# A change to a kernel

A Trainium2 kernel in raw Bass. Each change is traced through the code before it is run; then its result is given, and at the end why.

## The inputs

From the reference program:

~~~python
D_MODEL = 1024
BATCH = 1
SEQ = 1024
DEPTH = 2
N_MIXERS = 2
RMS_EPS = 1e-6
SB_HEADS = 8
SB_HEAD_DIM = D_MODEL // SB_HEADS
SB_WIDTH = SB_HEADS * SB_HEAD_DIM
Q_BLOCK = 128
HG_HEAD_K = 128
HG_HEADS = D_MODEL // HG_HEAD_K
HG_HEAD_V = D_MODEL // HG_HEADS
HG_KEY_WIDTH = HG_HEADS * HG_HEAD_K
HG_VALUE_WIDTH = HG_HEADS * HG_HEAD_V
CHUNK = 64
kernel_name = "hybrid_stickbreaking_hgrn2_trunk"
_drawn_inputs = setup_inputs
def setup_inputs(seed: int = 0) -> dict:
    key = jax.random.key(seed)
    ks = jax.random.split(key, 12)
    n_a = (DEPTH + 1) // 2
    n_b = DEPTH // 2
    def normal(k, shape, scale):
        return jax.random.normal(k, shape, jnp.float32) * scale
    return {
        "x": normal(ks[0], (BATCH, SEQ, D_MODEL), 1.0),
        "sb_norm": 1.0 + normal(ks[1], (n_a, D_MODEL), 0.02),
        "sb_w_in": normal(ks[2], (n_a, D_MODEL, 4 * SB_WIDTH), D_MODEL ** -0.5),
        "sb_q_gain": 1.0 + normal(ks[3], (n_a, SB_HEAD_DIM), 0.02),
        "sb_k_gain": 1.0 + normal(ks[4], (n_a, SB_HEAD_DIM), 0.02),
        "sb_w_out": normal(ks[5], (n_a, SB_WIDTH, D_MODEL), SB_WIDTH ** -0.5),
        "hg_norm": 1.0 + normal(ks[6], (n_b, D_MODEL), 0.02),
        "hg_w_in": normal(ks[7], (n_b, D_MODEL, 2 * HG_KEY_WIDTH + 2 * HG_VALUE_WIDTH), D_MODEL ** -0.5),
        "hg_o_gain": 1.0 + normal(ks[8], (n_b, HG_HEAD_V), 0.02),
        "hg_w_out": normal(ks[9], (n_b, HG_VALUE_WIDTH, D_MODEL), HG_VALUE_WIDTH ** -0.5),
        "hg_lb_logits": normal(ks[10], (DEPTH, HG_KEY_WIDTH), 0.1),
    }
def setup_inputs(seed=0):
    import zlib
    import numpy as np
    out = dict(_drawn_inputs(seed))
    spreads = {}
    factors = {'sb_norm': 4.118,
     'sb_q_gain': 8.0,
     'sb_k_gain': 8.0,
     'hg_norm': 3.879,
     'hg_o_gain': 5.51,
     'hg_lb_logits': 8.0}
    for name, (base, spread) in spreads.items():
        noise = np.random.default_rng([zlib.crc32(name.encode()), seed]).standard_normal(out[name].shape)
        drawn = base * np.exp(spread * noise) if base else spread * noise
        out[name] = __import__('jax').numpy.asarray(drawn.astype(out[name].dtype))
    for name, factor in factors.items():
        out[name] = (out[name] * factor).astype(out[name].dtype)
    return out
~~~

## The kernel

This version passes the check below. Parts that the changes do not touch are left out, as marked.

~~~python
from contextlib import ExitStack
import concourse.bass as bass
from concourse import mybir
ALU = mybir.AluOpType
ACT = mybir.ActivationFunctionType
AX = mybir.AxisListType
F32 = mybir.dt.float32
F32R = mybir.dt.float32r
I32 = mybir.dt.int32
P = 128
D_MODEL = 1024
SEQ = 1024
KT = D_MODEL // P
TILES = SEQ // P
HEADS = D_MODEL // P
# ... lines 16 to 23 left out
def build_trunk(nc, x, sb_norm, sb_w_in, sb_q_gain, sb_k_gain, sb_w_out,
                hg_norm, hg_w_in, hg_o_gain, hg_w_out, hg_lb_logits, out):
    x = x.rearrange("b s d -> (b s) d")
    out = out.rearrange("b s d -> (b s) d")
    mixed = nc.dram_tensor("mixed_scratch", (2, HEADS, P, SEQ), F32).ap()
    h1 = nc.dram_tensor("h1_scratch", (SEQ, D_MODEL), F32).ap()
    w_out_hi = nc.dram_tensor("w_out_hi_scratch", (2, D_MODEL, D_MODEL), F32).ap()
    w_out_lo = nc.dram_tensor("w_out_lo_scratch", (2, D_MODEL, D_MODEL), F32).ap()
    with ExitStack() as ctx:
        def sb(name, shape, dt=F32, into=ctx):
            return into.enter_context(nc.sbuf_tensor(name, shape, dt))
# ... lines 35 to 46 left out
            "lower": sb("lower", [P, HEADS]),
            "one_minus_lower": sb("one_minus_lower", [P, HEADS]),
        }
        stage = [sb(f"stage{i}", [P, KT, P]) for i in range(4)]
        m_in = [sb(f"m_in{i}", [P, HEADS, P]) for i in range(2)]
        def link(tag):
            def sem(name):
                return ctx.enter_context(nc.semaphore(f"{tag}_{name}"))
            return {"w_raw_loaded": [sem(f"w_raw_loaded{i}") for i in range(2)],
                    "w_hi_made": sem("w_hi_made"),
                    "w_lo_made": sem("w_lo_made"),
                    "w_parts_stored": [sem(f"w_parts_stored{i}") for i in range(2)],
                    "rows_free": sem("rows_free"),
                    "row_loaded": [sem(f"row_loaded{r}") for r in range(HEADS)],
                    "stored": sem("mixed_stored"),
                    "m_loaded": [sem(f"m_loaded{i}") for i in range(2)],
                    "head_loaded": sem("head_loaded"),
                    "r_loaded": [sem(f"r_loaded{i}") for i in range(2)],
                    "last_hi_ready": sem("last_hi_ready"),
                    "last_ready": sem("last_ready"),
                    "m_hi_ready": sem("m_hi_ready"),
                    "m_ready": sem("m_ready")}
        links = [link("l0"), link("l1")]
        p_proj = [ctx.enter_context(nc.psum_tensor(f"p_proj{i}", [P, 4, P], F32)) for i in range(2)]
        p_pair = [ctx.enter_context(nc.psum_tensor(f"p_pair{i}", [P, 4, P], F32)) for i in range(2)]
        hg_w = {name: [ctx.enter_context(nc.semaphore(f"g_{name}{i}")) for i in range(4)]
                for name in ("w_loaded", "w_hi_ready", "w_ready")}
        hg_w["proj_done"] = ctx.enter_context(nc.semaphore("g_proj_done"))
        with ExitStack() as first_layer:
            ut_hi = sb("ut_hi", [P, KT, SEQ], F32R, first_layer)
            ut_lo = sb("ut_lo", [P, KT, SEQ], F32R, first_layer)
            w_qkv_hi = sb("w_qkv_hi", [P, KT, 3, P], F32R, first_layer)
            w_qkv_lo = sb("w_qkv_lo", [P, KT, 3, P], F32R, first_layer)
            w_gate_hi = sb("w_gate_hi", [P, KT, P], F32R, first_layer)
            w_gate_lo = sb("w_gate_lo", [P, KT, P], F32R, first_layer)
            parts = {"hi": [w_qkv_hi[:, :, i, :] for i in range(3)], "lo": [w_qkv_lo[:, :, i, :] for i in range(3)],
                     "last_hi": w_gate_hi[:, :, :], "last_lo": w_gate_lo[:, :, :]}
            small_inputs = {"q_gain": sb_q_gain, "k_gain": sb_k_gain, "o_gain": hg_o_gain, "logits": hg_lb_logits}
            build_attention(nc, consts, small_inputs, x, sb_norm, stage, m_in, links[0], sb_w_in,
                            (sb_w_out[0], w_out_hi[0], w_out_lo[0]),
                            ut_hi, ut_lo, w_qkv_hi, w_qkv_lo, w_gate_hi, w_gate_lo, parts, p_proj, p_pair, mixed[0])
            next_hi = ctx.enter_context(nc.sbuf_tensor("next_hi", [P, KT, SEQ], F32R, side="right"))
            next_lo = ctx.enter_context(nc.sbuf_tensor("next_lo", [P, KT, SEQ], F32R, side="right"))
            w_qf_hi = ctx.enter_context(nc.sbuf_tensor("w_qf_hi", [P, KT, 2, P], F32R, side="right"))
            w_qf_lo = ctx.enter_context(nc.sbuf_tensor("w_qf_lo", [P, KT, 2, P], F32R, side="right"))
            build_output_projection(nc, "l0", consts, stage, m_in, links[0], mixed[0], ut_hi, ut_lo, x, h1,
                                    parts, p_proj, p_pair,
# ... lines 94 to 96 left out
        parts = {"hi": [w_qf_hi[:, :, 0, :], w_qf_hi[:, :, 1, :], w_ig_hi[:, :, 1, :]],
                 "lo": [w_qf_lo[:, :, 0, :], w_qf_lo[:, :, 1, :], w_ig_lo[:, :, 1, :]],
                 "last_hi": w_ig_hi[:, :, 0, :], "last_lo": w_ig_lo[:, :, 0, :]}
# ... lines 100 to 127 left out
def load_mixed_early(sp, m_in, mixed, link, k):
    if k < 2:
        sp.wait_ge(link["stored"], 16 * EARLY)
        load_mixed(sp, m_in, mixed, k, slice(0, EARLY)).then_inc(link["m_loaded"][k], 16)
    elif k == 2:
        sp.wait_ge(link["stored"], 16 * (HEADS - 1))
        for i in range(2):
            load_mixed(sp, m_in, mixed, i, slice(EARLY, EARLY + 1)).then_inc(link["head_loaded"], 16)
    else:
        sp.wait_ge(link["m_ready"], 3)
        for i in range(2):
            load_mixed(sp, m_in, mixed, 2 + i, slice(0, HEADS - 1)).then_inc(link["m_loaded"][i], 16)
def load_first_residuals(sp, stage, residual, link):
    for i in range(2):
        sp.dma_start(flat(stage[2 + i]), residual[i * P:(i + 1) * P, :]).then_inc(link["r_loaded"][i], 16)
def multiply_row(pe, banks, parts, tile, w_hi, w_lo, link, h):
    pe.wait_ge(link["m_ready"], tile + 1 if h < EARLY else 3)
    pe.wait_ge(link["row_loaded"][h], 32)
    for half in range(2):
        cols = slice(half * HALF, (half + 1) * HALF)
        matmul_exact(pe, banks[half][:, :, :].rearrange("p a b -> p (a b)"), parts["hi"][tile][:, h, :],
                     parts["lo"][tile][:, h, :], w_hi[:, h, cols], w_lo[:, h, cols], h == 0, False)
# ... lines 150 to 173 left out
def load_columns(sp, stage, w_in, h, p):
    columns = w_in[0, :, bass.ds(p * D_MODEL + h * P, P)]
    return sp.dma_start(stage[p][:, :, :], columns.rearrange("(k p) c -> p k c", p=P))
# ... lines 177 to 183 left out
def load_raw_half(sp, m_in, w_out, link, group, j):
    i, cols = split_rows(j)
    if j >= 2:
        sp.wait_ge(link["w_parts_stored"][i], group * 64 + 32)
    rows = w_out[0][bass.ds((group * 2 + j // 2) * P, P), cols]
    sp.dma_start(flat(m_in[0])[:, cols], rows).then_inc(link["w_raw_loaded"][i], 16)
# ... lines 190 to 199 left out
def store_half(sp, m_in, w_out, link, group, j):
    i, cols = split_rows(j)
    sp.wait_ge(link["w_lo_made"], group * 4 + j + 1)
    for part in range(2):
        sp.dma_start(w_out[1 + part][bass.ds((group * 2 + j // 2) * P, P), cols],
                     flat(m_in[1 - part])[:, cols]).then_inc(link["w_parts_stored"][i], 16)
def split_and_store(sp, m_in, w_out, link, group):
    load_raw_half(sp, m_in, w_out, link, group, 0)
    load_raw_half(sp, m_in, w_out, link, group, 1)
    store_half(sp, m_in, w_out, link, group, 0)
    load_raw_half(sp, m_in, w_out, link, group, 2)
    store_half(sp, m_in, w_out, link, group, 1)
    load_raw_half(sp, m_in, w_out, link, group, 3)
    store_half(sp, m_in, w_out, link, group, 2)
    store_half(sp, m_in, w_out, link, group, 3)
    for i in range(2):
        sp.wait_ge(link["w_parts_stored"][i], group * 64 + 64)
def load_w_out(sp, w_hi, w_lo, w_out, link, r):
    for part, dst in ((1, w_hi), (2, w_lo)):
        sp.dma_start(dst[:, r, :].bitcast(F32), w_out[part][r * P:(r + 1) * P, :]).then_inc(link["row_loaded"][r], 16)
def load_mixed(sp, m_in, mixed, i, heads):
    return sp.dma_start(m_in[i % 2][:, heads, :],
                        mixed[heads, :, i * P:(i + 1) * P].rearrange("h p t -> p h t"))
def build_attention(nc, c, small_inputs, x, gain, stage, m_in, link, w_in, w_out, ut_hi, ut_lo,
                    w_qkv_hi, w_qkv_lo, w_gate_hi, w_gate_lo, parts, p_proj, p_pair, mixed):
    Z_UNITS = [1, 1, 1, 1, 2, 2, 2, 2]
    ENDS = [sum(Z_UNITS[:i + 1]) for i in range(TILES)]
    UNITS = ENDS[-1]
    NAT, GATE = TILES, 2
    def unit_blocks(i, u):
        if i == 4:
            return (slice(0, 3), slice(3, 5))[u]
        return slice(4 * u, min(4 * u + 4, i + 1))
# ... lines 233 to 241 stand in the diff
                           3: [("scores", 0, 5)],
                           4: [("scores", 0, 6)],
                           5: [("scores", 0, 7)],
# ... lines 245 to 257 left out
    LAST = {"before": {0: [("scores", 0, 7), ("row", 0, 0), ("row", 0, 1), ("outputs", 0, 2), ("mixed", 0, 2),
                           ("turn", 0, 6), ("row", 0, 2), ("head7", 0, 0), ("row", 0, 3), ("row", 0, 4), ("turn", 0, 7),
                           ("row", 0, 5), ("outputs", 0, 3), ("head7", 0, 1), ("mixed", 0, 3),
                           ("row", 0, 6)] +
                          [("row", 1, r) for r in range(HEADS - 1)]},
# ... lines 263 to 269 stand in the diff
        def psum(name, shape):
            return ctx.enter_context(nc.psum_tensor("a_" + name, shape, F32))
        def sem(name):
            return ctx.enter_context(nc.semaphore("a_" + name))
# ... lines 274 to 282 left out
        kt_lo = [sb(f"kt_lo{b}", [P, SEQ], F32R) for b in range(2)]
        v_hi = [sb(f"v_hi{b}", [P, TILES, P], F32R) for b in range(2)]
        v_lo = [sb(f"v_lo{b}", [P, TILES, P], F32R) for b in range(2)]
# ... lines 286 to 293 stand in the diff
        x_squares = m_in[0][:, :, :].rearrange("p a b -> p (a b)")
# ... lines 295 to 301 left out
        p_o = psum("p_o", [P, 2, P])
        w_loaded = [sem(f"w_loaded{p}") for p in range(4)]
        w_hi_ready = [sem(f"w_hi_ready{p}") for p in range(4)]
        w_ready = [sem(f"w_ready{p}") for p in range(4)]
# ... lines 306 to 321 left out
        z_done = sem("z_done")
# ... lines 323 to 328 stand in the diff
        o_done = sem("o_done")
# ... lines 330 to 378 left out
        def known_first(h):
# ... lines 380 to 385 stand in the diff
            def load_out(r):
                if r < KT - 1:
                    sp.wait_ge(link["rows_free"], r + 1)
                else:
                    sp.wait_ge(proj_done, USES * HEADS)
                load_w_out(sp, ut_hi, ut_lo, w_out, link, r)
            def load(h, p):
# ... lines 393 to 398 stand in the diff
                             gated[b][:, :]).then_inc(o_stored, 16)
# ... lines 400 to 405 left out
            for p in range(3):
                load_half_columns(sp, stage, w_in, 0, p, 0).then_inc(w_loaded[p], 16)
            load_x(1)
            for p in range(3):
                load_half_columns(sp, stage, w_in, 0, p, 1).then_inc(second_loaded, 16)
# ... lines 411 to 423 left out
            for layer in range(2):
# ... lines 425 to 441 stand in the diff
            store(HEADS - 2, 0)
            for p in (2, 3):
                sp.wait_ge(w_ready[p], HEADS)
# ... lines 445 to 451 left out
        def _(act):
            def split_hi(h, p):
                if not known_first(h):
                    act.wait_ge(proj_done, USES * (h - 1) + (NAT if p < 3 else USES))
# ... lines 456 to 461 stand in the diff
                else:
                    act.wait_ge(second_loaded, 16 * 3)
                act.activation(w_qkv_hi[:, 4 * u:4 * u + 4, p, :], stage[p][:, 4 * u:4 * u + 4, :],
                               ACT.Copy).then_inc((first_hi_ready, w_hi_ready[p])[u], 1)
# ... lines 466 to 473 left out
            def stream_hi(i, halves=range(2)):
                for half in halves:
                    use = 2 * i + half
                    act.wait_ge(x_turned, use + 1)
                    act.activation(ut_hi[:, 4 * half:4 * half + 4, i * P:(i + 1) * P],
                                   p_z[use % 3][:, :].rearrange("p (a b) -> p a b", a=4),
                                   ACT.Copy).then_inc(ut_hi_ready, 1)
            def sigmoids(h, b, i):
                for u in range(Z_UNITS[i]):
                    blocks = unit_blocks(i, u)
                    width = (blocks.stop - blocks.start) * P
                    unit = ENDS[i] - Z_UNITS[i] + u
# ... lines 486 to 495 stand in the diff
                    act.activation(beta[i % 2][:, cols], p_z[unit % 3][:, 0:width], ACT.Sigmoid,
                                   scale=inv_rms[b][i][:, 0:1]).then_inc(sigmoids_ready, 1)
            def attend(h, b, plan, when, i):
                for what, d, tile in plan[when].get(i, []):
                    head, half = of_head(h, b, d)
                    if what == "scores":
                        sigmoids(head, half, tile)
                    elif what == "turn":
# ... lines 504 to 513 stand in the diff
                act.activation(parts["last_hi"][:, 4 * part:4 * part + 4, :],
                               gated[b][:, part * HALF:(part + 1) * HALF].rearrange("p (a b) -> p a b", b=P),
# ... lines 516 to 527 stand in the diff
                    act.wait_ge(o_stored, 16 * (n - 1))
                act.activation(gated[nb][:, t * HALF:(t + 1) * HALF], p_wide[i % 2],
                               ACT.Sigmoid).then_inc(gate_sigmoid, 1)
            def step(h, b, plan, projects):
                n, nb = h + 1, 1 - b
                for i in range(USES):
# ... lines 534 to 541 left out
                    if projects and i >= 3 and i % 2 == 1:
                        m = (i - 3) // 2
                        act.wait_ge(qk_turned, PAIRS * n + m + 1)
                        if known_first(n) and m == 0:
                            act.wait_ge(dve_made, 1)
                        if not (isinstance(n, int) and n < 2):
                            act.wait_ge(z_done, UNITS * (n - 1))
                        bank = turn_bank(plan, ("qk", m))
                        cols = slice(2 * m * P, (2 * m + 2) * P)
                        act.activation(qt_hi[nb][:, cols], bank[:, 0:2, :].rearrange("p a b -> p (a b)"),
# ... lines 552 to 557 stand in the diff
                        if t >= 4 or not known_first(n):
                            act.wait_ge(qk_turned, PAIRS * n + (t - 4) // 2 + 1)
                            act.wait_ge(v_ready, NAT * n + t - 3)
                        act.activation(raw[t % 4][:, :, :],
                                       p_proj[i % 2][:, 0:3, :],
                                       ACT.Copy).then_inc(raw_ready, 1)
                    if projects and i == 3:
                        split_hi(n, 3)
# ... lines 566 to 571 stand in the diff
                    if known_first(n) and i == NAT:
                        act.wait_ge(dve_made, 2)
                        act.activation(c["lower"][:, :], c["logit_gap"][:, :], ACT.Sigmoid)
                        act.activation(c["one_minus_lower"][:, :], c["logit_gap"][:, :], ACT.Sigmoid,
# ... lines 576 to 581 stand in the diff
            split_hi_half(0, 0)
            split_hi_half(1, 0)
# ... lines 584 to 591 left out
        def _(dve):
            def split_lo(h, p):
                if not known_first(h):
                    dve.wait_ge(proj_done, USES * (h - 1) + (NAT if p < 3 else USES))
# ... lines 596 to 619 left out
            def stream_lo(i, halves=range(2)):
                for half in halves:
                    use = 2 * i + half
                    dve.wait_ge(ut_hi_ready, use + 1)
                    part = (slice(None), slice(4 * half, 4 * half + 4), slice(i * P, (i + 1) * P))
                    dve.tensor_tensor(ut_lo[part], p_z[use % 3][:, :].rearrange("p (a b) -> p a b", a=4),
                                      ut_hi[part].bitcast(F32), ALU.subtract).then_inc(ut_ready, 1)
            def weigh(h, i):
                width = (i + 1) * P
                if known_first(h) and i == 0:
                    dve.wait_ge(pool_made, 8)
                dve.wait_ge(sigmoids_ready, UNITS * h + ENDS[i])
                chain = skip[i % 2][:, 0:width + 1][:, ::-1]
                dve.tensor_tensor_scan(chain, chain, diagonal[:, SEQ - width:SEQ + 1][:, ::-1], 0.0, ALU.mult,
                                       ALU.add).then_inc(scan_done, 1)
# ... lines 635 to 640 stand in the diff
                    order = [("turn", 1, 4), ("turn", 1, 5), ("scores", 1, 6)]
                for what, d, tile in order:
# ... lines 643 to 648 stand in the diff
                        split_mixed_lo(dve, m_in, parts, link, tile)
                    elif what == "head7":
                        last_head_lo(half, tile)
                    elif what == "turn":
                        for u in range(Z_UNITS[tile]):
                            event = w_event(plan, d, ENDS[tile] - Z_UNITS[tile] + u)
                            split_weights(head, tile, u, turn_bank(plan, event))
            def last_head_lo(b, part):
                dve.wait_ge(link["last_hi_ready"], part + 1)
                dve.tensor_tensor(parts["last_lo"][:, 4 * part:4 * part + 4, :],
# ... lines 659 to 671 stand in the diff
                dve.wait_ge(gate_ready, GATE * h + g // 2 + 1)
                cols = slice(2 * g * P, (2 * g + 2) * P)
# ... lines 674 to 681 left out
            def step(h, b, plan, projects):
                n, nb = h + 1, 1 - b
                for i in range(USES):
# ... lines 685 to 693 left out
                    if known_first(n) and i == NAT:
# ... lines 695 to 697 left out
                        dve.tensor_tensor(c["logit_gap"][:, :], c["logits"][:, 1, :], c["logits"][:, 0, :],
                                          ALU.subtract).then_inc(dve_made, 1)
                    attend(h, b, plan, "before", i)
                    if projects and i >= 3 and i % 2 == 1:
                        m = (i - 3) // 2
                        dve.wait_ge(qk_hi_ready, PAIRS * n + m + 1)
                        if not (isinstance(n, int) and n < 2):
                            dve.wait_ge(z_done, UNITS * (n - 1))
                        bank = turn_bank(plan, ("qk", m))
                        cols = slice(2 * m * P, (2 * m + 2) * P)
                        dve.tensor_tensor(qt_lo[nb][:, cols], bank[:, 0:2, :].rearrange("p a b -> p (a b)"),
                                          qt_hi[nb][:, cols].bitcast(F32), ALU.subtract)
                        dve.scalar_tensor_tensor(out=kt_lo[nb][:, cols],
# ... lines 711 to 716 stand in the diff
                        if t >= 2 or not known_first(n):
# ... lines 718 to 720 left out
                        for part in range(2):
                            dve.tensor_tensor_reduce(squares[part][:, :], raw[t % 4][:, part, :],
                                                     raw[t % 4][:, part, :], 1.0, 0.0, ALU.mult, ALU.add,
                                                     sum_sq[t % 2][:, part:part + 1]).then_inc(sums_ready, 1)
                        if not (isinstance(n, int) and n < 2):
                            dve.wait_ge(o_done, PAIRS * (n - 1))
                        dve.tensor_copy(v_hi[nb][:, t, :], raw[t % 4][:, 2, :]).then_inc(v_hi_ready, 1)
                        dve.wait_ge(v_hi_ready, NAT * n + t + 1)
                        dve.tensor_tensor(v_lo[nb][:, t, :], raw[t % 4][:, 2, :], v_hi[nb][:, t, :].bitcast(F32),
                                          ALU.subtract).then_inc(v_ready, 1)
# ... lines 731 to 753 left out
        def _(pool):
# ... lines 755 to 775 left out
            def step(h, b, plan, projects):
# ... lines 777 to 779 left out
                for i in range(NAT):
# ... lines 781 to 799 left out
                    if i >= 4 or not known_first(n):
                        pool.wait_ge(qk_turned, PAIRS * n + (i - 4) // 2 + 1)
# ... lines 802 to 805 left out
        def _(pe):
            def bank_is_read(h, plan, event):
                events = turns_of(plan)
                at = events[event]
                if plan is LAST:
                    h = h - 1
# ... lines 812 to 818 stand in the diff
                if before[0] == "w":
                    pe.wait_ge(wt_ready, UNITS * (h if before[1] == 0 else h + 1) + before[2] + 1)
                else:
                    pe.wait_ge(qk_ready, PAIRS * (h + 1) + before[1] + 1)
# ... lines 823 to 836 left out
            def turn_qk(h, m, plan):
# ... lines 838 to 840 left out
                bank = turn_bank(plan, ("qk", m))
# ... lines 842 to 845 left out
            def scores(h, b, i):
# ... lines 847 to 863 left out
            def turn_weights(h, plan, d, j):
                pe.wait_ge(weights_ready, TILES * of_head(h, 0, d)[0] + j + 1)
                for u in range(Z_UNITS[j]):
                    event = w_event(plan, d, ENDS[j] - Z_UNITS[j] + u)
                    bank_is_read(h, plan, event)
                    blocks = unit_blocks(j, u)
# ... lines 870 to 873 left out
            def attend(h, b, plan, when, i):
                for what, d, tile in plan[when].get(i, []):
                    head, half = of_head(h, b, d)
                    if what == "scores":
                        scores(head, half, tile)
                    elif what == "outputs":
                        outputs(head, half, tile)
                    elif what == "turn":
                        turn_weights(h, plan, d, tile)
                    elif what == "row":
                        if tile == 0 and d == 0:
                            pe.wait_ge(gate_ready, GATE * HEADS)
                        if tile == 0 and d == 1:
                            pe.wait_ge(sigmoids_ready, UNITS * HEADS)
                        multiply_row(pe, (p_proj, p_pair)[d], parts, d, ut_hi, ut_lo, link, tile)
            def outputs(h, b, g):
                pe.wait_ge(wt_ready, UNITS * h + ENDS[2 * g + 1])
# ... lines 891 to 900 stand in the diff
            def project_first():
                bank = p_proj[0][:, 0:3, :].rearrange("p a b -> p (a b)")
# ... lines 903 to 926 left out
            def step(h, b, plan, projects):
                n, nb = h + 1, 1 - b
                for i in range(USES):
# ... lines 930 to 932 left out
                    if projects:
                        kind, t = projection(plan, i)
                        if i >= 2:
                            before, which = projection(plan, i - 2)
# ... lines 937 to 945 left out
                        if i == 0:
                            for p in range(3):
                                pe.wait_ge(w_ready[p], n + 1)
                        if (kind, t) == ("gate", 0):
                            pe.wait_ge(w_ready[3], n + 1)
                        if known_first(n) and i < TILES:
                            pe.wait_ge(ut_ready, 2 * i + 1)
                        for kt in range(KT):
                            if known_first(n) and i < TILES and kt == KT // 2:
                                pe.wait_ge(ut_ready, 2 * i + 2)
                            if i >= 3 and i % 2 == 1 and kt == (KT - 2 if plan is SQUEEZED and i == 9 else 2):
# ... lines 957 to 962 stand in the diff
                                                    ut_hi[:, kt, rows], ut_lo[:, kt, rows],
                                                    w_qkv_hi[:, kt, :, :].rearrange("p a b -> p (a b)"),
                                                    w_qkv_lo[:, kt, :, :].rearrange("p a b -> p (a b)"),
                                                    kt == 0, kt == KT - 1)
                            else:
                                cols = slice(t * HALF, (t + 1) * HALF)
                                last = matmul_exact(pe, p_wide[i % 2], w_gate_hi[:, kt, :],
                                                    w_gate_lo[:, kt, :], ut_hi[:, kt, cols], ut_lo[:, kt, cols],
                                                    kt == 0, kt == KT - 1)
# ... lines 972 to 978 stand in the diff
            keep_running(6)
# ... lines 980 to 982 left out
def build_output_projection(nc, tag, c, stage, m_in, link, mixed, w_hi, w_lo, residual, dst,
# ... lines 984 to 987 left out
    if next_weights is not None:
        w_in, w, w_qf_hi, w_qf_lo = next_weights
    with ExitStack() as ctx:
        def sb(name, shape, dt=F32):
            return ctx.enter_context(nc.sbuf_tensor(f"{tag}_{name}", shape, dt))
        def sem(name):
            return ctx.enter_context(nc.semaphore(f"{tag}_{name}"))
# ... lines 995 to 1149 left out
        def _(pe):
# ... lines 1151 to 1169 left out
            def project_first_half(p, until):
                if ahead[p] == 0:
                    pe.wait_ge(lo_ready, TILES)
                    pe.wait_ge(w["w_ready"][p], 1)
                    pe.wait_ge(h_ready, 2 * (TILES - 2) + p + 1)
                for kt in range(ahead[p], until):
                    last = matmul_exact(pe, p_y[p], w_qf_hi[:, kt, p, :], w_qf_lo[:, kt, p, :],
                                        ut_hi[:, kt, 0:HALF], ut_lo[:, kt, 0:HALF], kt == 0, kt == KT - 1)
                ahead[p] = until
                if until == KT:
                    last.then_inc(w["proj_done"], 1)
            pe.wait_ge(link["row_loaded"][HEADS - 1], 32)
            pe.wait_ge(link["last_ready"], 2)
            for i in range(2):
                for half in range(2):
                    product(i, half, [HEADS - 1]).then_inc(y_done, 1)
            for i in range(2, TILES):
# ... lines 1187 to 1198 left out
def build_hgrn(nc, c, stage, m_in, link, w, w_in, w_out, ut_hi, ut_lo,
               w_qf_hi, w_qf_lo, w_ig_hi, w_ig_lo, parts, p_proj, p_pair, mixed, residual):
    L = len(LEVELS)
    MASKED = L - 1
    SPLIT_AT = [3, 4, 6, 7]
    HALVES = SEQ // 2
    USES = 8
    BLOCK = 32
    PARTIALS = SEQ // BLOCK
    with ExitStack() as ctx:
        def sb(name, shape, dt=F32):
            return ctx.enter_context(nc.sbuf_tensor("g_" + name, shape, dt))
        def psum(name, shape):
            return ctx.enter_context(nc.psum_tensor("g_" + name, shape, F32))
        def sem(name):
            return ctx.enter_context(nc.semaphore("g_" + name))
# ... lines 1215 to 1224 left out
        scores = [rows[:, :].rearrange("p (m t) -> p m t", m=TILES) for rows in score_rows]
# ... lines 1226 to 1246 left out
        w_loaded, w_hi_ready, w_ready = w["w_loaded"], w["w_hi_ready"], w["w_ready"]
# ... lines 1248 to 1269 left out
        o_done = sem("o_done")
# ... lines 1271 to 1299 left out
        def known_first(h):
            return isinstance(h, int) and h <= 0
# ... lines 1302 to 1320 left out
            def load(h, p):
                if not known_first(h):
                    sp.wait_ge(w_ready[p], h)
                load_columns(sp, stage, w_in, h, p).then_inc(w_loaded[p], 16)
# ... lines 1325 to 1936 left out
~~~

## The check

Each version is built for the chip and then run in the instruction-level simulator with its race detector on. The run must end, and the outputs must be finite and agree with the reference within bounds. A version can fail by a data race, a semaphore race, a deadlock, NaN or inf, wrong values, a read of memory that it has not written, or a refusal by the build. The simulator fills memory that was never written with NaN and refuses most reads of bytes that still belong to an earlier tile. The race detector takes semaphore waits and drains, with what follows from them, as order. Queue order serves between TensorE's matmuls and transposes, except in the row-tile case below; on another engine it does not order a compute instruction's write after an earlier compute instruction's read, whatever the distance. It also counts as data races, when nothing orders them, two engines on one PSUM bank and 32-partition quadrant, reads included; two matmuls from different row tiles of one tiling mode into one bank and quadrant; and two Pool instructions in which different Q7 cores both read or both write the same 16 partitions, the cores being counted from each operand's start partition. A wait on an engine's compute instruction covers its earlier compute instructions. Most reads of SBUF or PSUM bytes last written under another tensor's name are refused, padding included.

## Change 1, to the kernel above

~~~diff
--- before.py
+++ after.py
@@ -233,9 +233,9 @@
     USES = NAT + GATE
     PAIRS = TILES // 2
     FIRST = {"before": {}, "after": {}}
-    PLAIN = {"before": {i: [("scores", 0, i)] for i in range(TILES)},
-             "after": {i: ([("outputs", 0, (i - 3) // 2)] if i >= 3 and i % 2 == 1 else []) +
-                       ([("turn", 0, i - 1)] if 1 <= i <= TILES else []) for i in range(USES)}}
+    PLAIN = {"before": {i: [("scores", 0, i)] if i < TILES else [] for i in range(USES)},
+             "middle": {i: [("settle", 0, i - 1)] for i in range(1, TILES + 1)},
+             "after": {i: [("outputs", 0, (i - 3) // 2)] for i in range(3, USES, 2)}}
     SQUEEZED = {"before": {0: [("scores", 0, 0), ("scores", 0, 1)],
                            1: [("turn", 0, 0), ("turn", 0, 1), ("scores", 0, 2), ("scores", 0, 3)],
                            2: [("turn", 0, 2), ("turn", 0, 3), ("scores", 0, 4)],
@@ -263,7 +263,10 @@
             "after": {}}
     IN_ORDER = [("qkv", i) for i in range(NAT)] + [("gate", half) for half in range(GATE)]
     GATE_EARLY = IN_ORDER[:6] + [("gate", 0), ("qkv", 6), ("qkv", 7), ("gate", 1)]
-    SPLIT_AT = [5, 6, 7, 9]
+    SPLIT_AT = [1, 2, 3, 4]
+    QUARTER = P // 4
+    OUTPUTS_AT = KT // 2
+    CARRIED = HEADS - 2
     with ExitStack() as ctx:
         def sb(name, shape, dt=F32):
             return ctx.enter_context(nc.sbuf_tensor("a_" + name, shape, dt))
@@ -286,8 +289,8 @@
         gated = [sb(f"gated{b}", [P, SEQ]) for b in range(2)]
         beta = [sb(f"beta{i}", [P, SEQ]) for i in range(2)]
         skip = [sb(f"skip{i}", [P, SEQ + 1]) for i in range(2)]
-        wt_hi = sb("wt_hi", [P, TILES, 2, P], F32R)
-        wt_lo = sb("wt_lo", [P, TILES, 2, P], F32R)
+        wt_hi = sb("wt_hi", [P, 2, 4, TILES, QUARTER], F32R)
+        wt_lo = sb("wt_lo", [P, 2, 4, TILES, QUARTER], F32R)
         diagonal = sb("diagonal", [P, SEQ + 1])
         x_tile = beta
         normed = skip
@@ -323,6 +326,8 @@
         sigmoids_ready = sem("sigmoids_ready")
         scan_done = sem("scan_done")
         weights_ready = sem("weights_ready")
+        flipped = sem("flipped")
+        carried = [sem(f"carried{i}") for i in range(2)]
         weights_turned = sem("weights_turned")
         wt_hi_ready = sem("wt_hi_ready")
         wt_ready = sem("wt_ready")
@@ -380,6 +385,12 @@
             return isinstance(h, int) and h <= 0
         def splits_rows(h):
             return not isinstance(h, int)
+        def is_carried(h):
+            return not isinstance(h, int) or h < CARRIED
+        def turned_units(h, unit):
+            return UNITS * (h - CARRIED) + unit
+        def by_quarter(bank, blocks):
+            return bank[:, 0:blocks, :].rearrange("p s (g i) -> p g s i", i=QUARTER)
         block = ctx.enter_context(nc.Block())
         @block.sync
         def _(sp):
@@ -393,6 +404,32 @@
                 if not known_first(h):
                     sp.wait_ge(w_ready[p], h)
                 load_columns(sp, stage, w_in, h, p).then_inc(w_loaded[p], 16)
+            def carry(h, j):
+                sp.wait_ge(flipped, TILES * h + j + 1)
+                if j >= 2 or not known_first(h):
+                    sp.wait_ge(o_done, PAIRS * h + j // 2)
+                run = (j + 1) * QUARTER
+                for g in range(4):
+                    dst = wt_lo[:, j % 2, g, 0:j + 1, :].bitcast(F32).rearrange("(c p) s i -> p c (s i)", c=4)
+                    src = skip[j % 2][g * QUARTER:(g + 1) * QUARTER, 0:4 * run].rearrange("p (c r) -> p c r", c=4)
+                    sp.dma_start(dst, src).then_inc(carried[j % 2], 16)
+            def carry_and_split(h, group):
+                load_raw_half(sp, m_in, w_out, link, group, 0)
+                load_raw_half(sp, m_in, w_out, link, group, 1)
+                carry(h, 0)
+                carry(h, 1)
+                store_half(sp, m_in, w_out, link, group, 0)
+                load_raw_half(sp, m_in, w_out, link, group, 2)
+                store_half(sp, m_in, w_out, link, group, 1)
+                load_raw_half(sp, m_in, w_out, link, group, 3)
+                carry(h, 2)
+                store_half(sp, m_in, w_out, link, group, 2)
+                carry(h, 3)
+                store_half(sp, m_in, w_out, link, group, 3)
+                for j in range(4, TILES):
+                    carry(h, j)
+                for i in range(2):
+                    sp.wait_ge(link["w_parts_stored"][i], group * 64 + 64)
             def store(h, b):
                 sp.wait_ge(o_gated, PAIRS * h + PAIRS)
                 sp.dma_start(mixed[bass.ds(h, 1), :, :].rearrange("o p s -> p (o s)"),
@@ -425,17 +462,15 @@
                 sp.dma_start(c["logits"][:, layer, :],
                              small_inputs["logits"][layer].rearrange("(h d) -> d h", d=P),
                              allow_slow_non_contiguous=True).then_inc(small_loaded, 16)
-            for p in range(4):
-                load(2, p)
+            for j in range(TILES):
+                carry(0, j)
             store(0, 0)
-            for p in range(4):
-                load(3, p)
             with sp.Fori(0, 2) as pair:
                 for b in (1, 0):
-                    split_and_store(sp, m_in, w_out, link, pair * 2 + 1 - b)
+                    carry_and_split(pair * 2 + 2 - b, pair * 2 + 1 - b)
                     store(pair * 2 + 2 - b, b)
-                    for p in range(4):
-                        load(pair * 2 + 5 - b, p)
+            for j in range(TILES):
+                carry(HEADS - 3, j)
             store(HEADS - 3, 1)
             for k in range(2):
                 load_mixed_early(sp, m_in, mixed, link, k)
@@ -456,6 +491,9 @@
                 act.wait_ge(w_loaded[p], 16 * h + 16)
                 dst = w_qkv_hi[:, :, p, :] if p < 3 else w_gate_hi[:, :, :]
                 act.activation(dst, stage[p][:, :, :], ACT.Copy).then_inc(w_hi_ready[p], 1)
+            def load(h, p):
+                act.wait_ge(w_ready[p], h)
+                load_columns(act, stage, w_in, h, p).then_inc(w_loaded[p], 16)
             def split_hi_half(p, u):
                 if u == 0:
                     act.wait_ge(w_loaded[p], 16)
@@ -486,10 +524,13 @@
                     act.wait_ge(z_done, UNITS * h + unit + 1)
                     if u == 0:
                         act.wait_ge(rms_ready, TILES * h + i + 1)
-                        if i >= 2:
-                            act.wait_ge(weights_turned, UNITS * h + ENDS[i - 2])
-                        elif not known_first(h):
-                            act.wait_ge(weights_turned, UNITS * (h - 1) + ENDS[i + 6])
+                        if is_carried(h) or h == CARRIED and i < 2:
+                            if i >= 2 or not known_first(h):
+                                act.wait_ge(carried[i % 2], 64 * (PAIRS * h + i // 2))
+                        elif i >= 2:
+                            act.wait_ge(weights_turned, turned_units(h, ENDS[i - 2]))
+                        else:
+                            act.wait_ge(weights_turned, turned_units(h - 1, ENDS[i + 6]))
                     cols = slice(blocks.start * P, blocks.stop * P)
                     act.activation(skip[i % 2][:, cols], p_z[unit % 3][:, 0:width], ACT.Sigmoid,
                                    scale=inv_rms[b][i][:, 2:3])
@@ -504,10 +545,18 @@
                         for u in range(Z_UNITS[tile]):
                             event = w_event(plan, d, ENDS[tile] - Z_UNITS[tile] + u)
                             copy_weights(head, tile, u, turn_bank(plan, event))
+                    elif what == "settle":
+                        for u in range(Z_UNITS[tile]):
+                            settle_weights(head, tile, u)
                     elif what == "mixed":
                         split_mixed_hi(act, m_in, parts, link, tile)
                     elif what == "head7":
                         last_head_hi(half, tile)
+            def settle_weights(h, j, u):
+                act.wait_ge(carried[j % 2], 64 * (PAIRS * h + j // 2 + 1))
+                blocks = unit_blocks(j, u)
+                act.activation(wt_hi[:, j % 2, :, blocks, :], wt_lo[:, j % 2, :, blocks, :].bitcast(F32),
+                               ACT.Copy).then_inc(wt_hi_ready, 1)
             def last_head_hi(b, part):
                 act.wait_ge(proj_done, USES * HEADS)
                 act.wait_ge(o_gated, PAIRS * (HEADS - 1) + 2 * part + 2)
@@ -516,12 +565,11 @@
                                ACT.Copy).then_inc(link["last_hi_ready"], 1)
             def copy_weights(h, j, u, bank):
                 unit = ENDS[j] - Z_UNITS[j] + u
-                act.wait_ge(weights_turned, UNITS * h + unit + 1)
-                if not (known_first(h) and j < 2):
-                    act.wait_ge(o_done, PAIRS * h + j // 2)
+                act.wait_ge(weights_turned, turned_units(h, unit + 1))
+                act.wait_ge(o_done, PAIRS * h + j // 2)
                 blocks = unit_blocks(j, u)
-                act.activation(wt_hi[:, blocks, j % 2, :],
-                               bank[:, 0:blocks.stop - blocks.start, :], ACT.Copy).then_inc(wt_hi_ready, 1)
+                act.activation(wt_hi[:, j % 2, :, blocks, :],
+                               by_quarter(bank, blocks.stop - blocks.start), ACT.Copy).then_inc(wt_hi_ready, 1)
             def gate_sigmoids(n, nb, i, t):
                 act.wait_ge(proj_done, USES * n + i + 1)
                 if not (isinstance(n, int) and n < 2):
@@ -552,6 +600,8 @@
                                        ACT.Copy)
                         act.activation(kt_hi[nb][:, cols], bank[:, 2:4, :].rearrange("p a b -> p (a b)"),
                                        ACT.Copy, scale=c["qk_gain"][:, 0:1]).then_inc(qk_hi_ready, 1)
+                    if plan is PLAIN:
+                        attend(h, b, plan, "middle", i)
                     kind, t = projection(plan, i)
                     if projects and kind == "qkv":
                         act.wait_ge(proj_done, USES * n + i + 1)
@@ -566,6 +616,9 @@
                     if projects and i == 8 and not (isinstance(n, int) and n == HEADS - 1):
                         for p in range(3):
                             split_hi(n + 1, p)
+                    if plan is FIRST and i == USES - 1:
+                        for p in range(3):
+                            load(2, p)
                     if plan is SQUEEZED and i == USES - 1:
                         gate_sigmoids(n, nb, i, t)
                     attend(h, b, plan, "after", i)
@@ -576,6 +629,11 @@
                                        scale=-1.0)
                     if projects and kind == "gate" and not (plan is SQUEEZED and i == USES - 1):
                         gate_sigmoids(n, nb, i, t)
+                    if plan is PLAIN and i == 5:
+                        load(h + 2, 3)
+                    if plan is PLAIN and i == USES - 1 and not (isinstance(h, int) and h == HEADS - 3):
+                        for p in range(3):
+                            load(h + 3, p)
                     if splits_rows(h) and i in SPLIT_AT:
                         split_half_hi(act, m_in, link, h - 1, SPLIT_AT.index(i))
             square_x(0)
@@ -635,6 +693,12 @@
                 dve.wait_ge(scan_done, TILES * h + i + 1)
                 dve.tensor_tensor(beta[i % 2][:, 0:width], beta[i % 2][:, 0:width],
                                   skip[i % 2][:, 1:width + 1], ALU.mult).then_inc(weights_ready, 1)
+            def flip(h, i):
+                width = (i + 1) * P
+                dve.wait_ge(weights_ready, TILES * h + i + 1)
+                dve.transpose(skip[i % 2][:, 0:width].rearrange("p (c s i) -> p s c i", c=4, i=QUARTER),
+                              beta[i % 2][:, 0:width].rearrange("p (s c i) -> p s c i", c=4, i=QUARTER)
+                              ).then_inc(flipped, 1)
             def attend(h, b, plan, when, i):
                 order = plan[when].get(i, [])
                 if plan is SQUEEZED and when == "after" and i == USES - 1:
@@ -643,6 +707,11 @@
                     head, half = of_head(h, b, d)
                     if what == "scores":
                         weigh(head, tile)
+                        if plan is PLAIN:
+                            flip(head, tile)
+                    elif what == "settle":
+                        for u in range(Z_UNITS[tile]):
+                            refine_weights(head, tile, u)
                     elif what == "outputs":
                         gate_outputs(head, half, tile)
                     elif what == "mixed":
@@ -659,13 +728,17 @@
                                   gated[b][:, part * HALF:(part + 1) * HALF].rearrange("p (a b) -> p a b", b=P),
                                   parts["last_hi"][:, 4 * part:4 * part + 4, :].bitcast(F32),
                                   ALU.subtract).then_inc(link["last_ready"], 1)
+            def refine_weights(h, j, u):
+                dve.wait_ge(wt_hi_ready, UNITS * h + ENDS[j] - Z_UNITS[j] + u + 1)
+                part = (slice(None), j % 2, slice(None), unit_blocks(j, u), slice(None))
+                dve.tensor_tensor(wt_lo[part], wt_lo[part].bitcast(F32), wt_hi[part].bitcast(F32),
+                                  ALU.subtract).then_inc(wt_ready, 1)
             def split_weights(h, j, u, bank):
                 dve.wait_ge(wt_hi_ready, UNITS * h + ENDS[j] - Z_UNITS[j] + u + 1)
-                if not (known_first(h) and j < 2):
-                    dve.wait_ge(o_done, PAIRS * h + j // 2)
+                dve.wait_ge(o_done, PAIRS * h + j // 2)
                 blocks = unit_blocks(j, u)
-                dve.tensor_tensor(wt_lo[:, blocks, j % 2, :], bank[:, 0:blocks.stop - blocks.start, :],
-                                  wt_hi[:, blocks, j % 2, :].bitcast(F32),
+                dve.tensor_tensor(wt_lo[:, j % 2, :, blocks, :], by_quarter(bank, blocks.stop - blocks.start),
+                                  wt_hi[:, j % 2, :, blocks, :].bitcast(F32),
                                   ALU.subtract).then_inc(wt_ready, 1)
             def gate_outputs(h, b, g):
                 dve.wait_ge(o_done, PAIRS * h + g + 1)
@@ -711,6 +784,8 @@
                                                  in0=bank[:, 2:4, :].rearrange("p a b -> p (a b)"),
                                                  scalar=c["qk_gain"][:, 0:1], in1=kt_hi[nb][:, cols].bitcast(F32),
                                                  op0=ALU.mult, op1=ALU.subtract).then_inc(qk_ready, 1)
+                    if plan is PLAIN:
+                        attend(h, b, plan, "middle", i)
                     kind, t = projection(plan, i)
                     if projects and kind == "qkv":
                         dve.wait_ge(raw_ready, NAT * n + t + 1)
@@ -812,7 +887,7 @@
                 if at < 2:
                     if plan is not FIRST:
                         pe.wait_ge(qk_ready, PAIRS * (h + 1))
-                        if not known_first(h):
+                        if plan is not PLAIN:
                             pe.wait_ge(wt_ready, UNITS * h)
                     return
                 before = next(key for key, value in events.items() if value == at - 2)
@@ -891,10 +966,12 @@
                 pe.wait_ge(v_ready, NAT * h + 2 * g + 2)
                 if g >= 1 or not known_first(h):
                     pe.wait_ge(o_gated, PAIRS * h + g)
+                o_quarters = p_o[:, :, :].rearrange("p a (g i) -> p a g i", i=QUARTER)
                 for s in range(2 * g + 2):
-                    o = p_o[:, :, :] if s <= 2 * g else p_o[:, 1, :]
-                    w_h = wt_hi[:, s, :, :] if s <= 2 * g else wt_hi[:, s, 1, :]
-                    w_l = wt_lo[:, s, :, :] if s <= 2 * g else wt_lo[:, s, 1, :]
+                    tiles = slice(0, 2) if s <= 2 * g else 1
+                    o = o_quarters[:, tiles, :, :]
+                    w_h = wt_hi[:, tiles, :, s, :]
+                    w_l = wt_lo[:, tiles, :, s, :]
                     last = matmul_exact(pe, o, v_hi[b][:, s, :], v_lo[b][:, s, :], w_h, w_l,
                                         s == 0, s == 2 * g + 1)
                 last.then_inc(o_done, 1)
@@ -957,6 +1034,8 @@
                                 turn_qk(h, (i - 3) // 2, plan)
                             if known_first(n) and i + 1 < TILES and kt == KT // 2:
                                 turn_x(i + 1)
+                            if plan is PLAIN and kt == OUTPUTS_AT:
+                                attend(h, b, plan, "after", i)
                             if kind == "qkv":
                                 rows = slice(t * P, (t + 1) * P)
                                 last = matmul_exact(pe, p_proj[i % 2][:, 0:3, :].rearrange("p a b -> p (a b)"),
@@ -972,7 +1051,8 @@
                                 if isinstance(n, int) and n == HEADS - 1 and i == USES - 1 and kt < KT - 1:
                                     last.then_inc(link["rows_free"], 1)
                         last.then_inc(proj_done, 1)
-                    attend(h, b, plan, "after", i)
+                    if plan is not PLAIN:
+                        attend(h, b, plan, "after", i)
             pe.wait_ge(pool_made, 3)
             keep_running(30)
             turn_x(0)
~~~

### Trace

1. Hunks in order.
   - PLAIN loses "turn", gains "middle" settles, and keeps outputs at i=3,5,7,9.
   - SPLIT_AT becomes [1,2,3,4]. QUARTER=32, OUTPUTS_AT=4 and CARRIED=6 are new.
   - `wt_hi`/`wt_lo` change shape to [P,2,4,8,32], with equal bytes. Semaphores `flipped` and `carried[0..1]` are new, with helpers.
   - SP gains `carry` and `carry_and_split`. Its loads for heads 2 and up go to ACT.
   - ACT has new slot waits, `settle_weights`, rebased `weights_turned` counts, and loads.
   - DVE gains `flip` and `refine_weights`.
   - PE has a changed bank wait, quartered output operands, and outputs at kt==4.

2. Layout. `flip` reads beta as (s c i) and writes skip as (c s i). With 32x32 blocks, skip[32g+i, c, s, i'] = weight[query 32g+i', key 128s+32c+i]. `carry` takes rows of group g and columns (c r), with r = 32(j+1), into wt_lo[32c+p, j%2, g, s, i']. That holds key 128s+32c+p and query 32g+i'. For j=0, 4*run=128=width; for j=7, 4*run=1024. The `o_quarters` order (a g i) is query 128a+32g+i, so the math is right.

3. Is the carry destination legal? `rearrange("(c p) s i -> p c (s i)", c=4)` makes dim 0 equal to 32 partitions and dim 1 a step of 32 partitions. The Trainium skill's DMA page says such an SBUF-side pattern builds and runs, but that the chip takes the partition only from dim 0, so the data lands elsewhere. It also says that flat indexing reads the step as a move to another partition. The check is made in the simulator. Under flat reading, c=1 reaches partitions 32..63 as intended. Under the chip's reading the step is 32*2048*4 = 262144 bytes, outside the tensor. No printed line shows which reading the simulator applies, so this stays the main risk.

4. Does skip/beta reuse hold? Each carry adds 4*16=64. For h=0, i=2, ACT waits `carried[0]` for 64, so carry(0,0) is finished. SP issued it after `flipped`, so DVE has finished reading beta and writing skip. For i=7, h=3 the wait is 64*(12+3)=960, and tile 5 is the 15th use of parity 1. At h=6, i=0 the wait is 64*24=1536, which is all six carried heads. At h=6, i=2 it is turned_units(6, 1)=1. At h=7, i=0 it is turned_units(6, 10)=10. Closed.

5. Can a `carried` wait be met by a later carry's early increments? Carry(h,2) waits `o_done` 4h+1. That output needs `wt_ready` for tiles 0 and 1, so settles 0 and 1 passed their waits earlier. Carry(h+1,0) waits 4(h+1). Every next carry of one parity follows completion of the former, so partial counts do not mix.

6. Are wt_hi/wt_lo overwritten while PE reads them? Carry j waits `o_done` 4h+j//2, and settle follows carry. `refine_weights` waits for that unit's `wt_hi_ready`, so ACT has read wt_lo before the in-place subtract. Outputs wait for `wt_ready`. At h=6, `copy_weights` j=0 waits for 24 outputs. Closed.

7. Does the DVE chain hold on its own engine? The product increments `weights_ready`, and flip waits 8h+i+1 before reading beta and overwriting skip. Scan column `width` is multiplied by initial 0.0 and may hold finite old weights, which is harmless. Whether anything wrote it first was already decided outside this change.

8. Can the step deadlock in heads 1..4? At i=1 ACT settles tile 0, and carry 0 precedes every `store_half`. At i=2 tile 1 is settled, and carry 1 also precedes store 0. At i=3, SP reaches carry 2 after store 1, whose low half is made at the end of i=2. Carry 2 waits for outputs 0, issued by PE at i=3, kt=4, needing only tiles 0 and 1. The qk turn is at kt=2, before it, so ACT's qk wait passes first. At i=4, carry 3 follows store 2, whose split is at the end of i=3. Carry 4 follows store 3, split at the end of i=4, and is needed at i=5. For i=5, outputs 1 needs tile 3, settled at i=4. At i=9, outputs 3 needs tile 7, settled at i=8. No cycle is visible.

9. Raw halves: load 2 waits for stores of half 0, load 3 for stores of half 1. Load 3 comes before carry 2, so SP does not withhold it from ACT at i=4. `store(h)` needs gate outputs at i=9 and precedes the next head's carry, first needed at i=1. Closed.

10. Weight loads on ACT. FIRST at i=9 loads head 2 for p<3 after `w_ready` 2; head 1's high split is at i=8. PLAIN h loads (h+2,3) at i=5, after the high split at i=3, and (h+3,p) at i=9 after that at i=8. For h=4 the last is head 7; h=5 is skipped for p<3 and loads (7,3). Each load waits until both splits have read `stage[p]`. The low split's exact place is left out.

11. PE banks. PLAIN turns only qk. For at<2 it waits `qk_ready` 4(h+1); for at=2,3 it waits for the qk two before. SQUEEZED waits `wt_ready` 72, which six refined heads supply. `turns_of` is left out. Outputs at kt=4 write p_o, apart from p_proj's accumulation bank, and PE finishes matmuls in program order.

12. Operands. wt slices merge to [4, n*32], or to three free dims for the moving pair [2,4,32], 256 columns. `by_quarter` has three free dims, reading one PSUM input. Transpose blocks are 32 wide and aligned. PE reads wt_lo after DVE wrote it as F32R. Buffer sizes are unchanged.

13. The synchronization closes throughout. The riskiest new access is the carry's destination of step 3. Its ordering is closed by `act.wait_ge(carried[j % 2], 64 * (PAIRS * h + j // 2 + 1))`, while its addressing is right only under flat reading. Since the page says such a pattern builds and runs, and the check is by simulator, a narrow pass is forecast. If it is modelled as on the chip, the access goes out of bounds or leaves wt_lo unwritten.

Verdict before the run: it passes the check (chance of passing: 60 in 100).

### Result

The version was refused by the build.

~~~text
AssertionError: Cannot rearrange SBTensorHandle or PSumTensorHandle across different partitions
  line 85, in build_trunk: build_attention(nc, consts, small_inputs, x, sb_norm, stage, m_in, links[0], sb_w_in,
  line 395, in build_attention: @block.sync
  line 466, in _: carry(0, j)
  line 413, in carry: dst = wt_lo[:, j % 2, g, 0:j + 1, :].bitcast(F32).rearrange("(c p) s i -> p c (s i)", c=4)
~~~

## Trying a fix

Step 3 found this fault: in line 413, reached from `carry(0, j)`, `c=4` splits the partitions of `wt_lo`, which the build refuses as a rearrange "across different partitions". One DMA per `g` and `c` is needed: 16 per carry, so both `carried` waits must count 256, not 64.

~~~diff
--- before.py
+++ after.py
@@ -411,7 +411,8 @@
                 run = (j + 1) * QUARTER
                 for g in range(4):
-                    dst = wt_lo[:, j % 2, g, 0:j + 1, :].bitcast(F32).rearrange("(c p) s i -> p c (s i)", c=4)
-                    src = skip[j % 2][g * QUARTER:(g + 1) * QUARTER, 0:4 * run].rearrange("p (c r) -> p c r", c=4)
-                    sp.dma_start(dst, src).then_inc(carried[j % 2], 16)
+                    for c4 in range(4):
+                        dst = wt_lo[c4 * QUARTER:(c4 + 1) * QUARTER, j % 2, g, 0:j + 1, :].bitcast(F32)
+                        src = skip[j % 2][g * QUARTER:(g + 1) * QUARTER, c4 * run:(c4 + 1) * run]
+                        sp.dma_start(dst.rearrange("p s i -> p (s i)"), src).then_inc(carried[j % 2], 16)
             def carry_and_split(h, group):
                 load_raw_half(sp, m_in, w_out, link, group, 0)
@@ -527,5 +528,5 @@
                         if is_carried(h) or h == CARRIED and i < 2:
                             if i >= 2 or not known_first(h):
-                                act.wait_ge(carried[i % 2], 64 * (PAIRS * h + i // 2))
+                                act.wait_ge(carried[i % 2], 256 * (PAIRS * h + i // 2))
                         elif i >= 2:
                             act.wait_ge(weights_turned, turned_units(h, ENDS[i - 2]))
@@ -554,5 +555,5 @@
                         last_head_hi(half, tile)
             def settle_weights(h, j, u):
-                act.wait_ge(carried[j % 2], 64 * (PAIRS * h + j // 2 + 1))
+                act.wait_ge(carried[j % 2], 256 * (PAIRS * h + j // 2 + 1))
                 blocks = unit_blocks(j, u)
                 act.activation(wt_hi[:, j % 2, :, blocks, :], wt_lo[:, j % 2, :, blocks, :].bitcast(F32),
~~~

Each DMA now takes 32 source partitions into 32 destination partitions with `run` contiguous elements, so no partition dimension is split, and the 16 blocks cover the same bytes. Both `carried` waits count every transfer, reaching 6144 per semaphore at the sixth head. The remaining risk is a fault hidden behind the refusal: the four-dimensional `dve.transpose`, the quartered matmul operands, or left-out bank helpers reading PLAIN. A pass is somewhat more likely than not. Chance of passing: 62 in 100.

The patched version stopped with an error in the simulator.

~~~text
RuntimeError: Attempt to wait on semaphore #216 l1_y_done but uncleared and last updated by a_ut_ready
~~~

### A second try, on top of the first

The first fault is gone: the build passes and the simulator stops at another one that it hid. Number 216 is now `l1_y_done`, but `a_ut_ready` updated it last and nobody cleared it. NeuronCores have 256 semaphores, of which some are reserved, and a later scope can reuse a number. The change's three additions, `flipped` and two `carried`, likely shifted later scopes onto uncleared numbers; the allocator is not printed. The old count must be restored in place. `weights_ready` can count scan, product and flip: three per tile for 48 carried tiles, then two, hence the offset 48. That frees `scan_done` and `flipped`. One `carried` takes the freed slot, counting 256 per tile. As tiles `j - 1` and `j` share an `o_done` count for odd `j`, SP must wait there for the earlier carry.

~~~diff
--- before.py
+++ after.py
@@ -325,8 +325,6 @@
         z_done = sem("z_done")
         sigmoids_ready = sem("sigmoids_ready")
-        scan_done = sem("scan_done")
+        carried = sem("carried")
         weights_ready = sem("weights_ready")
-        flipped = sem("flipped")
-        carried = [sem(f"carried{i}") for i in range(2)]
         weights_turned = sem("weights_turned")
         wt_hi_ready = sem("wt_hi_ready")
@@ -388,4 +386,8 @@
         def is_carried(h):
             return not isinstance(h, int) or h < CARRIED
+        def weighed(h, i):
+            if is_carried(h):
+                return 3 * (TILES * h + i)
+            return 2 * (TILES * h + i) + TILES * CARRIED
         def turned_units(h, unit):
             return UNITS * (h - CARRIED) + unit
@@ -406,5 +408,7 @@
                 load_columns(sp, stage, w_in, h, p).then_inc(w_loaded[p], 16)
             def carry(h, j):
-                sp.wait_ge(flipped, TILES * h + j + 1)
+                sp.wait_ge(weights_ready, weighed(h, j + 1))
+                if j % 2 == 1:
+                    sp.wait_ge(carried, 256 * (TILES * h + j))
                 if j >= 2 or not known_first(h):
                     sp.wait_ge(o_done, PAIRS * h + j // 2)
@@ -414,5 +418,5 @@
                         dst = wt_lo[c4 * QUARTER:(c4 + 1) * QUARTER, j % 2, g, 0:j + 1, :].bitcast(F32)
                         src = skip[j % 2][g * QUARTER:(g + 1) * QUARTER, c4 * run:(c4 + 1) * run]
-                        sp.dma_start(dst.rearrange("p s i -> p (s i)"), src).then_inc(carried[j % 2], 16)
+                        sp.dma_start(dst.rearrange("p s i -> p (s i)"), src).then_inc(carried, 16)
             def carry_and_split(h, group):
                 load_raw_half(sp, m_in, w_out, link, group, 0)
@@ -528,5 +532,5 @@
                         if is_carried(h) or h == CARRIED and i < 2:
                             if i >= 2 or not known_first(h):
-                                act.wait_ge(carried[i % 2], 256 * (PAIRS * h + i // 2))
+                                act.wait_ge(carried, 256 * (TILES * h + i - 1))
                         elif i >= 2:
                             act.wait_ge(weights_turned, turned_units(h, ENDS[i - 2]))
@@ -555,5 +559,5 @@
                         last_head_hi(half, tile)
             def settle_weights(h, j, u):
-                act.wait_ge(carried[j % 2], 256 * (PAIRS * h + j // 2 + 1))
+                act.wait_ge(carried, 256 * (TILES * h + j + 1))
                 blocks = unit_blocks(j, u)
                 act.activation(wt_hi[:, j % 2, :, blocks, :], wt_lo[:, j % 2, :, blocks, :].bitcast(F32),
@@ -691,14 +695,14 @@
                 chain = skip[i % 2][:, 0:width + 1][:, ::-1]
                 dve.tensor_tensor_scan(chain, chain, diagonal[:, SEQ - width:SEQ + 1][:, ::-1], 0.0, ALU.mult,
-                                       ALU.add).then_inc(scan_done, 1)
-                dve.wait_ge(scan_done, TILES * h + i + 1)
+                                       ALU.add).then_inc(weights_ready, 1)
+                dve.wait_ge(weights_ready, weighed(h, i) + 1)
                 dve.tensor_tensor(beta[i % 2][:, 0:width], beta[i % 2][:, 0:width],
                                   skip[i % 2][:, 1:width + 1], ALU.mult).then_inc(weights_ready, 1)
             def flip(h, i):
                 width = (i + 1) * P
-                dve.wait_ge(weights_ready, TILES * h + i + 1)
+                dve.wait_ge(weights_ready, weighed(h, i) + 2)
                 dve.transpose(skip[i % 2][:, 0:width].rearrange("p (c s i) -> p s c i", c=4, i=QUARTER),
                               beta[i % 2][:, 0:width].rearrange("p (s c i) -> p s c i", c=4, i=QUARTER)
-                              ).then_inc(flipped, 1)
+                              ).then_inc(weights_ready, 1)
             def attend(h, b, plan, when, i):
                 order = plan[when].get(i, [])
@@ -939,5 +943,5 @@
                               skip_group_check=True).then_inc(z_done, 1)
             def turn_weights(h, plan, d, j):
-                pe.wait_ge(weights_ready, TILES * of_head(h, 0, d)[0] + j + 1)
+                pe.wait_ge(weights_ready, weighed(of_head(h, 0, d)[0], j) + 2)
                 for u in range(Z_UNITS[j]):
                     event = w_event(plan, d, ENDS[j] - Z_UNITS[j] + u)
~~~

The attention scope holds its old number of semaphores again, with `carried` in the slot of `scan_done`, so later scopes should get their former numbers. Each uncounted `carried` increment follows the counted ones, through SP's new wait or through `o_done`. New risks are a left-out use of `scan_done` or `weights_ready`, and `carried` reaching 12288. Wrong values or a race may still show later, but a pass is likely. Chance of passing: 77 in 100.

The patched version passed the check.

The run confirms that the patched version meets the check; it was not run on a chip. The first try says that step 3 found the build's fault. Step 3 named the access, but it expected the pattern to build and did not foresee the refusal. The last patch cures the semaphore fault, and the first patch's separate DMAs remain. That the three additions shifted later numbers is a guess at left-out lines, which the pass supports but does not prove alone. Given up are the two per-parity `carried` counts and the overlap of each odd carry with the one before. Merging or dropping other semaphores could have restored the count too. The message says "uncleared", so clearing the number before its reuse is another way, and the second try's "must be restored in place" is too strong.

## Why change 1 failed

The first rule comes from the builder: partitions belong to dim 0 of an SBUF or PSUM operand alone, so in a `rearrange` of an SBTensorHandle or PSumTensorHandle no factor of dim 0 may move into a later dim. The DMA page of the Trainium skill says that such a pattern builds and runs but mis-addresses; this builder refuses the view instead.

Before the change no DMA wrote `wt_lo`. `split_weights` on DVE filled it from PSUM with its partitions kept in dim 0.

The second rule comes from the simulator. A wait by a later scope, under another name, on a semaphore number that an ended scope has incremented and left uncleared at its old count is refused, because the old count could satisfy the wait. Before the change the attention scope held three fewer semaphores, and the passing check shows that no such wait was met. The second patch returns the scope to that total, and the error does not recur.

On a chip. The build refuses this version, so no program exists and nothing reaches a chip.

The trace in hindsight. Step 3 took "builds and runs" from the page as settled and asked only how the simulator would address the access. It left the builder's own check out of the question. It also credited the remark on flat indexing to the DMA page, but that remark stands on the SBUF page. The DMA page's advice, to block with separate DMAs or on the DRAM side, already marked the form as illegitimate. Step 13 then rested a pass at 60 on flat reading, against the page's warning.

Step 1 listed the new semaphores, and no later step asked which numbers the later scopes would then receive. The trace therefore missed the second fault, and step 13's "The synchronization closes throughout" is false.

Step 12 checked the matmul, ACT and DVE operands and omitted the carry's DMA operand. It also gave the moving pair three free dims. The steps are 1024 for the tile and 256 for the quarter, so these merge to [8, 32], still 256 columns. The counts in steps 4 and 11 (960, 1536, 10, 72) recount correctly for the change as written. The patched version passed with other `carried` counts and one more wait on SP, so its pass does not prove the ordering of steps 4 and 5 as the trace gave it.

To carry over. When a change adds a `rearrange` on an SBUF or PSUM tensor, check whether any factor of dim 0 ends up in a later dim. This builder refuses that on an SBTensorHandle or PSumTensorHandle, so the partition blocks need separate slices, or the regrouping must sit on the DRAM side. When a change adds semaphores, count them across all scopes as well: a later scope may receive a number that an earlier one left uncleared.
